# A change to a kernel

A Trainium2 kernel in Tile. Each change is traced through the code before it is run; then its result is given, and at the end why.

## The inputs

From the reference program:

~~~python
D_MODEL = 2048
BATCH = 1
SEQ = 512
DEPTH = 2
N_META = 16
CHUNK = 128
SUB = 16
EPS = 1e-6
RET_HEADS = 8
RET_DK = 128
RET_DV = 256
RET_QK = RET_HEADS * RET_DK
RET_W = RET_HEADS * RET_DV
ROPE_BASE = 10000.0
S5_W = 1024
S5_GH = 16
S5_G = S5_W // S5_GH
S5_P = 64
DT_MIN = 1e-3
DT_MAX = 1e-1
GLA_HEADS = 4
GLA_DK = 256
GLA_DV = 512
GLA_QK = GLA_HEADS * GLA_DK
GLA_W = GLA_HEADS * GLA_DV
GLA_RANK = 16
GLA_TAU = 16.0
IN_AB = 2 * RET_QK + 2 * RET_W + 2 * S5_W
OUT_AB = RET_W + S5_W
IN_C = 2 * GLA_QK + 2 * GLA_W + GLA_RANK
N_EVEN = (DEPTH + 1) // 2
N_ODD = DEPTH // 2
kernel_name = "hybrid_retention_s5_gla_meta"
_drawn_inputs = setup_inputs
def setup_inputs(seed: int = 0) -> dict:
    key = jax.random.key(seed)
    ks = jax.random.split(key, 24)
    f32 = jnp.float32
    def nrm(k, shape, scale):
        return jax.random.normal(k, shape, f32) * scale
    return {
        "x": nrm(ks[0], (BATCH, SEQ, D_MODEL), 1.0),
        "meta": nrm(ks[1], (N_META, D_MODEL), 1.0),
        "norm_ab_w": 1.0 + nrm(ks[2], (N_EVEN, D_MODEL), 0.02),
        "w_in_ab": nrm(ks[3], (N_EVEN, D_MODEL, IN_AB), D_MODEL ** -0.5),
        "ret_norm_w": 1.0 + nrm(ks[4], (N_EVEN, RET_W), 0.02),
        "s5_lam_re": -0.5 + nrm(ks[5], (N_EVEN, S5_G, S5_P), 0.01),
        "s5_lam_im": math.pi * jnp.arange(S5_P, dtype=f32) + nrm(ks[6], (N_EVEN, S5_G, S5_P), 0.01),
        "s5_log_dt": jax.random.uniform(ks[7], (N_EVEN, S5_G), f32, math.log(DT_MIN), math.log(DT_MAX)),
        "s5_b_re": nrm(ks[8], (N_EVEN, S5_G, S5_P, S5_GH), (2 * S5_GH) ** -0.5),
        "s5_b_im": nrm(ks[9], (N_EVEN, S5_G, S5_P, S5_GH), (2 * S5_GH) ** -0.5),
        "s5_c_re": nrm(ks[10], (N_EVEN, S5_G, S5_GH, S5_P), S5_P ** -0.5),
        "s5_c_im": nrm(ks[11], (N_EVEN, S5_G, S5_GH, S5_P), S5_P ** -0.5),
        "s5_d": nrm(ks[12], (N_EVEN, S5_W), 1.0),
        "s5_w_glu": nrm(ks[13], (N_EVEN, S5_W, S5_W), S5_W ** -0.5),
        "w_out_ab": nrm(ks[14], (N_EVEN, OUT_AB, D_MODEL), OUT_AB ** -0.5),
        "norm_c_w": 1.0 + nrm(ks[15], (N_ODD, D_MODEL), 0.02),
        "w_in_c": nrm(ks[16], (N_ODD, D_MODEL, IN_C), D_MODEL ** -0.5),
        "gla_w_gate": nrm(ks[17], (N_ODD, GLA_RANK, GLA_QK), GLA_RANK ** -0.5),
        "gla_b_gate": nrm(ks[18], (N_ODD, GLA_QK), 0.1),
        "gla_norm_w": 1.0 + nrm(ks[19], (N_ODD, GLA_W), 0.02),
        "w_out_c": nrm(ks[20], (N_ODD, GLA_W, D_MODEL), GLA_W ** -0.5),
        "final_norm_w": 1.0 + nrm(ks[21], (D_MODEL,), 0.02),
    }
def setup_inputs(seed=0):
    import zlib
    import numpy as np
    out = dict(_drawn_inputs(seed))
    spreads = {}
    factors = {'ret_norm_w': 5.05,
     's5_lam_re': 64.0,
     's5_lam_im': 38.4,
     's5_log_dt': 38.736,
     's5_b_re': 54.208,
     's5_b_im': 53.624,
     's5_c_re': 54.256,
     's5_c_im': 54.384,
     'norm_c_w': 2.833,
     'gla_b_gate': 2.754,
     'gla_norm_w': 18.443,
     'final_norm_w': 7.649}
    for name, (base, spread) in spreads.items():
        noise = np.random.default_rng([zlib.crc32(name.encode()), seed]).standard_normal(out[name].shape)
        drawn = base * np.exp(spread * noise) if base else spread * noise
        out[name] = __import__('jax').numpy.asarray(drawn.astype(out[name].dtype))
    for name, factor in factors.items():
        out[name] = (out[name] * factor).astype(out[name].dtype)
    return out
~~~

## The kernel

This version passes the check below. Parts that the changes do not touch are left out, as marked.

~~~python
import math
from contextlib import ExitStack
import numpy as np
import concourse.bass as bass
import concourse.tile as tile
from concourse import mybir
from concourse._compat import with_exitstack
F32 = mybir.dt.float32
F32R = mybir.dt.float32r
I32 = mybir.dt.int32
AF = mybir.ActivationFunctionType
ALU = mybir.AluOpType
AX = mybir.AxisListType
PSUM = bass.MemoryType.PSUM
DRAM = bass.MemoryType.DRAM
P = 128
D = 2048
KT = D // P
META = 16
SEQ = 512
L = META + SEQ
HALF = L // 2
NCH = SEQ // P
EPS = 1e-6
RH, RDK, RDV = 8, 128, 256
GH, GDK, GDV = 4, 256, 512
NG, GC, NP = 64, 16, 64
T = 8
NC8 = L // T
NPAIR = NG // 2
C_Q, C_K, C_V, C_ZA, C_U, C_ZB = 0, 1024, 2048, 4096, 6144, 7168
D_Q, D_K, D_V, D_Z, D_G = 0, 1024, 2048, 4096, 6144
MAGIC = 12582912.0
def host_tables():
    f = np.float32
    pos = np.arange(L, dtype=f)
    inv = np.power(f(10000.0), -np.arange(0, RDK, 2, dtype=f) / f(RDK)).astype(f)
    ang = (pos[:, None] * inv[None, :]).astype(f).astype(np.float64)
    c, s = np.cos(ang).T, np.sin(ang).T
    rope_c = np.concatenate([c, c], 0)
    rope_s = np.concatenate([-s, s], 0)
    lg = np.log1p(-np.exp2(-5.0 - np.arange(RH)))
    i = np.arange(P)
    qdec = np.exp(lg[:, None] * (i + 1.0))
    qdec = np.broadcast_to(qdec.reshape(1, RH * P), (P, RH * P))
    sc = RDK ** -0.5
    kinv = np.exp(-lg[None, :] * (i[:, None] + 1.0)) * sc
    kdec = np.exp(lg[None, :] * (P - 1.0 - i[:, None])) * sc
    kdecm = np.exp(lg[None, :] * (META - 1.0 - i[:, None])) * sc
    causal = (i[:, None] <= i[None, :]).astype(f)
    cst0 = np.concatenate([rope_c, rope_s, qdec, kinv, kdec, kdecm, causal], 1)
    ident = np.eye(P)
    hmask = (np.arange(GC)[None, :] == (i % GC)[:, None])
    levels = []
    for sz in (64, 32, 16, 8, 4, 2, 1):
        col = []
        for b in range(P // (2 * sz)):
            for u in range(sz):
                m = (i // (2 * sz) == b) & (i % (2 * sz) < sz)
                col.append(m)
        levels.append(np.stack(col, 1))
    cst1 = np.concatenate(levels + [np.eye(P)], 1)
    cst = np.concatenate([ident, hmask], 1)
    return {k: np.ascontiguousarray(v.astype(f)) for k, v in dict(cst=cst, cst0=cst0, cst1=cst1).items()}
@with_exitstack
def tile_hybrid(ctx: ExitStack, tc: tile.TileContext, d: dict, out: bass.AP, dbg=None):
    nc = tc.nc
    V, A, PE, G = nc.vector, nc.scalar, nc.tensor, nc.gpsimd
    SCE = G
    dma = nc.sync.dma_start
    dma2 = nc.sync.dma_start
    dmab = nc.gpsimd.dma_start
    es = ctx.enter_context
    cpool = es(tc.tile_pool(name="cpool", bufs=1, side="left"))
    wpool = es(tc.tile_pool(name="wpool", bufs=3, side="left"))
    xpool = es(tc.tile_pool(name="xpool", bufs=1, side="left"))
    dpool = es(tc.tile_pool(name="dpool", bufs=1, space=DRAM))
    psm = es(tc.tile_pool(name="psm", bufs=2, space=PSUM))
    psx = es(tc.tile_pool(name="psx", bufs=4, space=PSUM))
    def mx(name):
        return psx.tile([P, 512], F32, name=name, tag="mx")
    def tap(key, src, row0=None, n=None):
        if dbg is not None and key in dbg:
            dst = dbg[key]
            dma(dst if row0 is None else dst[row0:row0 + n], src)
    cst = cpool.tile([P, P + GC], F32, name="cst")
    ident = cst[:, :P]
    hmask = cst[:, P:P + GC]
    vrows = cpool.tile([104, P], F32, name="vrows")
    vec_src = [("norm_ab_w", 16), ("ret_norm_w", 16), ("norm_c_w", 16), ("gla_norm_w", 16),
               ("final_norm_w", 16), ("s5_d", 8), ("gla_b_gate", 8)]
    voff, r0 = {}, 0
    for nm, n in vec_src:
        src = d[nm]
        if len(src.shape) == 2:
            src = src.rearrange("o n -> (o n)")
        dmab(vrows[r0:r0 + n], src.rearrange("(k p) -> k p", p=P))
        voff[nm] = r0
        r0 += n
    NV = r0
    wv = cpool.tile([P, NV], F32, name="wv")
    def vec(nm, k):
        return wv[:, voff[nm] + k:voff[nm] + k + 1]
    rb = cpool.tile([P, L], F32, name="rb")
    def rsqrt(pool, ms, shape, np_, tag):
        v = pool.tile(shape, F32, name="rs_v", tag=tag + "v")
        V.tensor_scalar(v[:np_], ms, EPS, None, op0=ALU.add)
        y = pool.tile(shape, F32, name="rs_y", tag=tag + "y", bufs=2)
        V.tensor_scalar(y.bitcast(I32)[:np_], v.bitcast(I32)[:np_], -0.5, 1597463007.0, op0=ALU.mult, op1=ALU.add)
        for _ in range(3):
            t = pool.tile(shape, F32, name="rs_t", tag=tag + "t")
            V.scalar_tensor_tensor(t[:np_], y[:np_], -0.5, y[:np_], op0=ALU.mult, op1=ALU.mult)
            V.tensor_tensor(t[:np_], t[:np_], v[:np_], op=ALU.mult)
            y2 = pool.tile(shape, F32, name="rs_y", tag=tag + "y", bufs=2)
            V.scalar_tensor_tensor(y2[:np_], t[:np_], 1.5, y[:np_], op0=ALU.add, op1=ALU.mult)
            y = y2
        return y
    WPRI = 3000
    def panel_steps(res, wsrc, row0, col, xs, tok0=0, x0=None, cols=P):
        nk = len(xs)
        n = (L - tok0) // 2
        x0 = tok0 if x0 is None else x0
        acc = psm.tile([P, 2, 512], F32, name="acc", tag="mm")
        CK = 4
        def load(kc):
            with tc.high_priority(offset=WPRI):
                wr = wpool.tile([P, CK, P], F32, name="wr")
                r = row0 + kc * CK * P
                dma(wr[:, :, :cols], wsrc[r:r + CK * P, col:col + cols].rearrange("(k p) m -> p k m", p=P))
                wh = wpool.tile([P, CK, P], F32R, name="wh")
                wl = wpool.tile([P, CK, P], F32R, name="wl")
                if cols < P:
                    G.memset(wh.bitcast(F32), 0.0)
                    G.memset(wl.bitcast(F32), 0.0)
                A.copy(wh[:, :, :cols], wr[:, :, :cols])
                V.tensor_tensor(wl[:, :, :cols], wr[:, :, :cols], wh.bitcast(F32)[:, :, :cols], op=ALU.subtract)
            return wh, wl
        for kc in range(nk // CK):
            wh, wl = load(kc)
            for k in range(CK):
                kk = kc * CK + k
                xh, xl = xs[kk]
                for pi, (a, b) in enumerate(((wh, xh), (wh, xl), (wl, xh))):
                    for hf in range(2):
                        PE.matmul(acc[:, hf, :n], a[:, k, :], b[:, x0 + hf * n:x0 + (hf + 1) * n],
                                  start=(kk == 0 and pi == 0), stop=(kk == nk - 1 and pi == 2))
            yield
        res.append(acc[:, :, :n])
    def panel(*a, **kw):
        res = []
        for _ in panel_steps(res, *a, **kw):
            pass
        return res[0]
    def panel_pair(a, b):
        res = [], []
        for _ in zip(panel_steps(res[0], *a), panel_steps(res[1], *b), strict=True):
            pass
        return res[0][0], res[1][0]
    def early():
        return tc.high_priority(offset=WPRI)
    def halves(ap):
        return ap.rearrange("p (a b) -> p a b", a=2)
    xhl = [(xpool.tile([P, L], F32R, name=f"xh{k}"), xpool.tile([P, L], F32R, name=f"xl{k}")) for k in range(KT)]
    xT_d = dpool.tile([KT, P, L], F32, name="xT_d")
    NB = 6
    TB = L // NB
    r0a_cm = tc.tile_pool(name="r0a", bufs=1, side="right")
    r0a = r0a_cm.__enter__()
    cst0 = r0a.tile([P, 2 * L + RH * P + 3 * RH + P], F32, name="cst0")
    o0 = 2 * L
    ropc, rops = cst0[:, :L], cst0[:, L:2 * L]
    qdec = cst0[:, o0:o0 + RH * P].rearrange("p (h i) -> p h i", h=RH)
    o0 += RH * P
    kinv, kdec, kdecm = (cst0[:, o0 + j * RH:o0 + (j + 1) * RH] for j in range(3))
    causal = cst0[:, o0 + 3 * RH:o0 + 3 * RH + P]
    p0_cm = tc.tile_pool(name="p0", bufs=1, side="left")
    p0 = p0_cm.__enter__()
    xt = [p0.tile([TB, D], F32, name="xt", tag="xt", bufs=6) for t in range(NB)]
    NS = 2
    with tc.high_priority(offset=10 * WPRI):
        dma(cst, d["cst"])
        for q in range(NS):
            cs_ = slice(q * (D // NS), (q + 1) * (D // NS))
            for t in range(NB):
                if t == 0:
                    dma(xt[t][0:META, cs_], d["meta"][:, cs_])
                    dma(xt[t][META:TB, cs_], d["x"][0, 0:TB - META, cs_])
                else:
                    dma(xt[t][:, cs_], d["x"][0, t * TB - META:(t + 1) * TB - META, cs_])
    dma(cst0, d["cst0"])
    pv = mx("pv")
    PE.transpose(pv[:, :NV], vrows[:NV], ident[:NV, :NV])
    V.tensor_copy(wv, pv[:, :NV])
    ssq = cpool.tile([TB, NB], F32, name="ssq")
    for k in range(KT):
        for hf in range(2):
            pt = mx("pt")
            for j in range(3):
                PE.transpose(pt[:, j * TB:(j + 1) * TB], xt[hf * 3 + j][:, k * P:(k + 1) * P], ident[:TB, :TB])
            sl = slice(hf * HALF, (hf + 1) * HALF)
            xh, xl = xhl[k]
            A.activation(xh[:, sl], pt[:, :HALF], AF.Copy, scale=vec("norm_ab_w", k))
            V.scalar_tensor_tensor(xl[:, sl], pt[:, :HALF], vec("norm_ab_w", k), xh.bitcast(F32)[:, sl],
                                   op0=ALU.mult, op1=ALU.subtract)
            raw = p0.tile([P, HALF], F32, name="raw", tag="raw", bufs=8)
            if hf:
                V.tensor_copy(raw, pt[:, :HALF])
            else:
                A.copy(raw, pt[:, :HALF])
            dmab(xT_d[k, :, sl], raw)
    for t in range(NB):
        junk = p0.tile([TB, D], F32, name="junk", tag="junk", bufs=2)
        if t % 2:
            V.scalar_tensor_tensor(junk, xt[t], 1.0, xt[t], op0=ALU.mult, op1=ALU.mult, accum_out=ssq[:, t:t + 1])
        else:
            A.activation(junk, xt[t], AF.Square, accum_out=ssq[:, t:t + 1])
    V.tensor_scalar(ssq, ssq, 1.0 / D, None, op0=ALU.mult)
    rs = rsqrt(cpool, ssq, [TB, NB], TB, "rs0")
    pr = [mx("pr0"), mx("pr1")]
    for t in range(NB):
        rsb = p0.tile([TB, P], F32, name="rsb", tag="rsb", bufs=2)
        V.tensor_copy(rsb, rs[:, t:t + 1].to_broadcast([TB, P]))
        PE.matmul(pr[t // 3][:, (t % 3) * TB:(t % 3 + 1) * TB], rsb, ident[:TB, :TB], start=True, stop=True)
    for hf in range(2):
        V.tensor_copy(rb[:, hf * HALF:(hf + 1) * HALF], pr[hf][:, :HALF])
    p0_cm.__exit__(None, None, None)
    s5p_cm = tc.tile_pool(name="s5p", bufs=1, side="left")
    s5p = s5p_cm.__enter__()
    sb_cm = tc.tile_pool(name="sb", bufs=1, side="left")
    sb = sb_cm.__enter__()
    s5a_cm = tc.tile_pool(name="s5a", bufs=1, side="left")
    s5a = s5a_cm.__enter__()
    rbh = halves(rb)
    V.tensor_tensor(ropc, ropc, rb, op=ALU.mult)
    V.tensor_tensor(rops, rops, rb, op=ALU.mult)
    w_in = d["w_in_ab"][0]
    w_out = d["w_out_ab"][0]
    u_d = dpool.tile([NG * GC, T, NC8], F32, name="u_d")
    k_d = dpool.tile([NG * GC, T * GC], F32, name="k_d")
    y_d = dpool.tile([8, P, 8, NC8], F32, name="y_d")
    ca_d = dpool.tile([8, 2, P, 4, T * GC], F32, name="ca_d")
    x_d = dpool.tile([8, P, 2, 4, NC8], F32, name="x_d")
    yg_d = dpool.tile([8, P, L], F32, name="yg_d")
    U = s5a.tile([P, NG, NC8], F32, name="U")
    St = s5a.tile([P, 2, NPAIR, NC8], F32, name="St")
    def u_out(m, acc):
        ut = r0a.tile([P, T, NC8], F32, name="ut", tag="vf", bufs=3)
        with early():
            for hf in range(2):
                V.tensor_tensor(ut[:, :, hf * 33:(hf + 1) * 33].rearrange("p t c -> p c t"),
                                acc[:, hf, :].rearrange("p (c t) -> p c t", t=T),
                                rb[:, hf * HALF:(hf + 1) * HALF].rearrange("p (c t) -> p c t", t=T), op=ALU.mult)
            dma(u_d[m * P:(m + 1) * P], ut)
        if m % 4 == 3:
            gs = slice((m - 3) * 8, (m + 1) * 8)
            for t in range(T):
                dmab(U[t * GC:(t + 1) * GC, gs],
                     u_d[(m - 3) * P:(m + 1) * P, t, :].rearrange("(g h) c -> h g c", h=GC))
    a0, a1 = panel_pair((w_in, 0, C_U, xhl), (w_in, 0, C_U + P, xhl))
    u_out(0, a0)
    u_out(1, a1)
    af = sb.tile([P, 4, NPAIR], F32, name="af")
    pw = sb.tile([P, T + 1, 2, NPAIR], F32, name="pw")
    A2 = s5p.tile([P, 2, 2, NPAIR], F32, name="A2")
    bb = [sb.tile([P, NPAIR, GC], F32, name=f"bb{j}") for j in range(2)]
    CT = [sb.tile([P, NPAIR, GC], F32, name=f"CT{j}") for j in range(2)]
    NQ = 32
    cnt = [0]
    def sm(shape=None, dt=F32):
        cnt[0] += 1
        return sd.tile(shape or [NQ, P], dt, name="z", tag="z", bufs=12)
    sd_cm = tc.tile_pool(name="sd", bufs=1, side="right")
    sd = sd_cm.__enter__()
    lr = sd.tile([NQ, P], F32, name="lr")
    li = sd.tile([NQ, P], F32, name="li")
    ld = sd.tile([NQ, 2], F32, name="ld")
    dma(lr, d["s5_lam_re"][0].rearrange("(r g) p -> r (g p)", g=2))
    dma(li, d["s5_lam_im"][0].rearrange("(r g) p -> r (g p)", g=2))
    dma(ld, d["s5_log_dt"][0].rearrange("(r g) -> r g", g=2))
    def ts(o, i, s1, s2, op0, op1=None):
        if op1 is None:
            V.tensor_scalar(o, i, s1, None, op0=op0)
        else:
            V.tensor_scalar(o, i, s1, s2, op0=op0, op1=op1)
    def tt(o, a, b, op):
        V.tensor_tensor(o, a, b, op=op)
    def stt(o, a, s, b, op0, op1):
        V.scalar_tensor_tensor(o, a, s, b, op0=op0, op1=op1)
    def dexp(o, x, shape):
        xc, n, r, p, n1, n2 = (sm(shape) for _ in range(6))
        ts(xc, x, 89.0, -104.0, ALU.min, ALU.max)
        ts(n, xc, 1.4426950408889634, MAGIC, ALU.mult, ALU.add)
        ts(n, n, MAGIC, None, ALU.subtract)
        stt(r, n, -0.693145751953125, xc, ALU.mult, ALU.add)
        stt(r, n, -1.42860682030941723e-6, r, ALU.mult, ALU.add)
        ts(p, r, 1.0 / 5040, None, ALU.mult)
        for c in (720, 120, 24, 6, 2, 1):
            stt(p, p, 1.0 / c, r, ALU.add, ALU.mult)
        ts(p, p, 1.0, None, ALU.add)
        ts(n1, n, 0.5, MAGIC, ALU.mult, ALU.add)
        ts(n1, n1, MAGIC, None, ALU.subtract)
        tt(n2, n, n1, ALU.subtract)
        for q in (n1, n2):
            e = sm(shape, I32)
            ts(e, q, 127.0, 8388608.0, ALU.add, ALU.mult)
            tt(p if q is n1 else o, p, e.bitcast(F32), ALU.mult)
    dt = sm([NQ, 2])
    dexp(dt, ld, [NQ, 2])
    dtb = dt.unsqueeze(2).to_broadcast([NQ, 2, NP])
    def v2(ap):
        return ap.rearrange("r (g p) -> r g p", g=2)
    mag, th = sd.tile([NQ, P], F32, name="mag"), sm()
    tmp = sm()
    tt(v2(tmp), v2(lr), dtb, ALU.mult)
    tt(v2(th), v2(li), dtb, ALU.mult)
    tr = sd.tile([NQ, P], F32, name="tr")
    n = sm()
    ts(n, th, 0.15915494309189535, MAGIC, ALU.mult, ALU.add)
    ts(n, n, MAGIC, None, ALU.subtract)
    stt(tr, n, -6.28125, th, ALU.mult, ALU.add)
    stt(tr, n, -0.0019350051879882812, tr, ALU.mult, ALU.add)
    stt(tr, n, -3.0199157395e-7, tr, ALU.mult, ALU.add)
    ts(tr, tr, 3.1415925, -3.1415925, ALU.min, ALU.max)
    dexp(mag, tmp, [NQ, P])
    sn, hs = sd.tile([NQ, P], F32, name="sn"), sd.tile([NQ, P], F32, name="hs")
    A.activation(sn, tr, AF.Sin)
    A.activation(hs, tr, AF.Sin, scale=0.5)
    abf = sd.tile([NQ, 4, P], F32, name="abf")
    are, aim, fre, fim = (abf[:, j, :] for j in range(4))
    cs = sm()
    stt(cs, hs, -2.0, hs, ALU.mult, ALU.mult)
    ts(cs, cs, 1.0, None, ALU.add)
    tt(are, mag, cs, ALU.mult)
    tt(aim, mag, sn, ALU.mult)
    den, t1, t2, nr = sm(), sm(), sm(), sm()
    tt(den, lr, lr, ALU.mult)
    tt(t1, li, li, ALU.mult)
    tt(den, den, t1, ALU.add)
    V.reciprocal(den, den)
    ts(nr, are, 1.0, None, ALU.subtract)
    tt(t1, nr, lr, ALU.mult)
    tt(t2, aim, li, ALU.mult)
    tt(t1, t1, t2, ALU.add)
    tt(fre, t1, den, ALU.mult)
    t1, t2 = sm(), sm()
    tt(t1, aim, lr, ALU.mult)
    tt(t2, nr, li, ALU.mult)
    tt(t1, t1, t2, ALU.subtract)
    tt(fim, t1, den, ALU.mult)
    pa = mx("pa")
    for j in range(4):
        PE.transpose(pa[:, j * NQ:(j + 1) * NQ], abf[:, j, :], ident[:NQ, :NQ])
    V.tensor_copy(af, pa[:, :4 * NQ].rearrange("p (j r) -> p j r", j=4))
    V.memset(pw[:, 0, 0, :], 1.0)
    V.memset(pw[:, 0, 1, :], 0.0)
    V.tensor_copy(pw[:, 1], af[:, 0:2])
    def cmul(dst, a, b, n):
        bb = [b[:, j:j + 1, :].to_broadcast([P, n, NPAIR]) if n > 1 else b[:, j:j + 1, :] for j in range(2)]
        for j in range(2):
            q = sd.tile([P, 4, NPAIR], F32, name="cm", tag="cm", bufs=2)[:, :n]
            tt(q, a[:, :, 1, :], bb[1 - j], ALU.mult)
            tt(dst[:, :, j, :], a[:, :, 0, :], bb[j], ALU.mult)
            tt(dst[:, :, j, :], dst[:, :, j, :], q, ALU.add if j else ALU.subtract)
    cmul(pw[:, 2:3], pw[:, 1:2], pw[:, 1], 1)
    cmul(pw[:, 3:5], pw[:, 1:3], pw[:, 2], 2)
    cmul(pw[:, 5:9], pw[:, 1:5], pw[:, 4], 4)
    for j in range(2):
        V.tensor_copy(A2[:, 0, j], pw[:, T, 0])
    ts(A2[:, 1, 0], pw[:, T, 1], -1.0, None, ALU.mult)
    V.tensor_copy(A2[:, 1, 1], pw[:, T, 1])
    bt = [sd.tile([P, NPAIR, GC], F32, name="bt", tag="tmp", bufs=3) for j in range(2)]
    for j, nm in enumerate(("s5_b_re", "s5_b_im")):
        for g in range(2):
            dma2(bt[j][g * NP:(g + 1) * NP], d[nm][0].rearrange("(r g) p h -> g p r h", g=2)[g])
    frb = af[:, 2, :].unsqueeze(2).to_broadcast([P, NPAIR, GC])
    fib = af[:, 3, :].unsqueeze(2).to_broadcast([P, NPAIR, GC])
    for j in range(2):
        q = sd.tile([P, NPAIR, GC], F32, name="bq", tag="tmp", bufs=3)
        tt(q, bt[1 - j], fib, ALU.mult)
        tt(bb[j], bt[j], frb, ALU.mult)
        tt(bb[j], bb[j], q, ALU.add if j else ALU.subtract)
    for j, nm in enumerate(("s5_c_re", "s5_c_im")):
        csrc = d[nm][0].rearrange("(m g) h p -> m (g h) p", g=8)
        for mg in range(2):
            cl = sd.tile([P, 4, 2, NP], F32, name="cl", tag="tmp", bufs=3)
            dma2(cl[:, :, 0, :], csrc[mg * 4:mg * 4 + 4].rearrange("m q p -> q m p"))
            A.copy(cl[:, :, 1, :], cl[:, :, 0, :])
            pc = mx("pc")
            for m4 in range(4):
                PE.transpose(pc[:, m4 * P:(m4 + 1) * P], cl[:, m4].rearrange("p a b -> p (a b)"), ident)
            for g in range(2):
                src = pc.rearrange("p (r g h) -> p r g h", g=2, h=GC)
                A.copy(CT[j][g * NP:(g + 1) * NP, mg * 16:(mg + 1) * 16, :], src[g * NP:(g + 1) * NP, :, g, :])
    sd_cm.__exit__(None, None, None)
    s1_cm = tc.tile_pool(name="s1", bufs=1, side="right")
    s1 = s1_cm.__enter__()
    def pwv(j, ps_):
        v = pw[:, 0:T, j, ps_][:, ::-1, :]
        return v.rearrange("p n r -> p r n").unsqueeze(3).to_broadcast([P, 4, T, GC])
    PT = {}
    for b4 in range(8):
        ps_ = slice(b4 * 4, b4 * 4 + 4)
        for j in range(2):
            o = s1.tile([P, 4, T, GC], F32, name="p1", tag="big", bufs=3)
            q = s1.tile([P, 4, T, GC], F32, name="p1q", tag="tmp", bufs=1)
            bv = [bb[i][:, ps_, :].unsqueeze(2).to_broadcast([P, 4, T, GC]) for i in range(2)]
            tt(q, bv[1], pwv(1 - j, ps_), ALU.mult)
            tt(o, bv[0], pwv(j, ps_), ALU.mult)
            tt(o, o, q, ALU.add if j else ALU.subtract)
            pp = mx("pp")
            for r in range(4):
                PE.transpose(pp[:, r * P:(r + 1) * P], o[:, r].rearrange("p t h -> p (t h)"), ident)
            w = s1.tile([P, 4, P], F32, name="P1T", tag="P1T", bufs=16)
            A.copy(w, pp.rearrange("p (r q) -> p r q", r=4))
# ... lines 415 to 427 left out
    r0b_cm = tc.tile_pool(name="r0b", bufs=1, side="right")
    r0b = r0b_cm.__enter__()
    for c in range(1, NC8 - 1):
        prev = St[:, :, :, c - 1]
        q1 = s5p.tile([P, 2, NPAIR], F32, name="sc1", tag="sc", bufs=4)
        q2 = s5p.tile([P, 2, NPAIR], F32, name="sc2", tag="sc", bufs=4)
# ... lines 434 to 437 left out
    sk_cm = tc.tile_pool(name="sk", bufs=1, side="right")
    sk = sk_cm.__enter__()
    bbD = [[sk.tile([P, 4, 2, GC], F32, name=f"bbD{i}{j}") for j in range(2)] for i in range(2)]
# ... lines 441 to 443 left out
    for b4 in range(8):
        ps_ = slice(b4 * 4, b4 * 4 + 4)
        CA = []
        for j in range(2):
            o = sk.tile([P, 4, T + 1, GC], F32, name="CA", tag="CA", bufs=4)
            q = sk.tile([P, 4, T + 1, GC], F32, name="CAq", tag="tmp", bufs=1)
# ... lines 450 to 471 left out
        kt = sk.tile([P, T * GC], F32, name="kt", tag="kt", bufs=2)
        A.copy(kt, pk[:, :P])
        stt(kt[:, :GC], hmask, vec("s5_d", b4), pk[:, :GC], ALU.mult, ALU.add)
        dma2(k_d[b4 * P:(b4 + 1) * P], kt)
    sk_cm.__exit__(None, None, None)
    s2_cm = tc.tile_pool(name="s2", bufs=1, side="right")
    s2 = s2_cm.__enter__()
    NP3 = 2
    P3 = [s2.tile([P, 8, T * GC], F32, name=f"P3{j}") for j in range(NP3)]
    for q in P3:
        V.memset(q, 0.0)
    def s5_out():
        for b4 in range(8):
            ps_ = slice(b4 * 4, b4 * 4 + 4)
            dmab(x_d[b4].rearrange("q j r c -> q j (r c)"), St[:, :, ps_, :].rearrange("p j r c -> p j (r c)"))
        for b4 in range(8):
            p3 = P3[b4 % NP3]
# ... lines 489 to 491 left out
            ca = s2.tile([P, 2, 4, T * GC], F32, name="ca", tag="ca", bufs=NP3)
            xs = s2.tile([P, 2, 4, NC8], F32, name="xs", tag="xs", bufs=NP3)
# ... lines 494 to 496 left out
            for j in range(2):
                dmab(xs[j * NP:(j + 1) * NP].rearrange("p g r c -> p g (r c)"),
                     x_d[b4].rearrange("(g p) j r c -> j p g (r c)", g=2)[j])
            Y = s2.tile([P, 8, NC8], F32, name="Y", tag="Y", bufs=2)
# ... lines 501 to 507 left out
            for g in range(2):
                A.copy(Y.rearrange("p (r g) c -> p r g c", g=2)[:, :, g, :],
                       py[g][:, :4 * NC8].rearrange("p (r c) -> p r c", r=4))
            dmab(y_d[b4], Y)
    def out_proj(wsrc, row0, os, tok0=0, x0=0, after=None):
        for m in range(KT):
            acc = panel(wsrc, row0, m * P, os, tok0=tok0, x0=x0)
            hv = halves(h[m][:, tok0:])
            with early():
                tt(hv, acc, hv, ALU.add)
            if after is not None:
                after(m)
    def split(pool, src, n, tag, bufs, scale=None):
        oh = pool.tile([P, n], F32R, name="oh", tag=tag + "h", bufs=bufs)
        ol = pool.tile([P, n], F32R, name="ol", tag=tag + "l", bufs=bufs)
        A.copy(oh, src)
        tt(ol, src, oh.bitcast(F32), ALU.subtract)
        return oh, ol
    NF1 = 8
    def s5_gelu():
        for m in range(8):
            yt = fpool.tile([P, T, NC8], F32, name="yt", tag="f", bufs=NF1)
            for t in range(T):
                dma(yt[:, t, :], y_d[m, t * GC:(t + 1) * GC].rearrange("h g c -> g h c"))
            yg = fpool.tile([P, L], F32, name="yg", tag="f", bufs=NF1)
            A.activation(yg.rearrange("p (c t) -> p c t", t=T), yt.rearrange("p t c -> p c t"), AF.Gelu_apprx_tanh)
            dma(yg_d[m], yg)
    def rope(col, decay=None):
        acc = panel(w_in, 0, col, xhl)
        q = r0a.tile([P, L], F32, name="q", tag="qk", bufs=3)
        sw = r0a.tile([P, L], F32, name="sw", tag="vf", bufs=3)
# ... lines 539 to 544 left out
        if decay is not None:
            tt(q[:, :META], q[:, :META], decay[:, :META], ALU.mult)
            qc = q[:, META:].rearrange("p (c i) -> p c i", c=NCH)
            tt(qc, qc, decay.unsqueeze(1).to_broadcast([P, NCH, P]), ALU.mult)
        return q
    def toks(c):
        return slice(META + c * P, META + (c + 1) * P)
    lg = np.log1p(-np.exp2(-5.0 - np.arange(RH)))
    def ret_panels(hd):
        k_ = rope(C_K + hd * RDK)
        q_ = rope(C_Q + hd * RDK, qdec[:, hd, :])
        vt = r0b.tile([P, NCH, RDV], F32, name="vt", tag="vt", bufs=1)
        vtm = r0b.tile([META, RDV], F32, name="vtm", tag="vtm", bufs=1)
        for j in range(2):
            acc = panel(w_in, 0, C_V + hd * RDV + j * P, xhl)
            vf = r0a.tile([P, L], F32, name="vf", tag="vf", bufs=3)
# ... lines 561 to 563 left out
            for c in range(NCH):
                PE.transpose(pt[:, c * P:(c + 1) * P], vf[:, toks(c)], ident)
            A.copy(vt[:, :, j * P:(j + 1) * P], pt.rearrange("p (c f) -> p c f", c=NCH))
            pm = mx("pvm")
            PE.transpose(pm[:META, :P], vf[:, :META], ident)
            A.copy(vtm[:, j * P:(j + 1) * P], pm[:META, :P])
        sz = []
        for j in range(2):
            acc = panel(w_in, 0, C_ZA + hd * RDV + j * P, xhl)
            z = r0b.tile([P, L], F32, name="sz", tag="sz", bufs=3)
# ... lines 574 to 576 left out
            sz.append(z)
        return k_, q_, vt, vtm, sz
    def ret_mix(hd, k_, q_, vt, vtm, sz):
        kw = r0b.tile([P, NCH - 1, P], F32, name="kw", tag="kw", bufs=1)
        kwm = r0b.tile([META, P], F32, name="kwm", tag="kwm", bufs=1)
        pt = mx("pkt")
        for c in range(NCH - 1):
            PE.transpose(pt[:, c * P:(c + 1) * P], k_[:, toks(c)], ident)
        PE.transpose(pt[:META, 3 * P:4 * P], k_[:, :META], ident)
        A.activation(kw, pt[:, :3 * P].rearrange("p (c f) -> p c f", c=3), AF.Copy, scale=kdec[:, hd:hd + 1])
        A.activation(kwm, pt[:META, 3 * P:], AF.Copy, scale=kdecm[:META, hd:hd + 1])
        st = r0b.tile([P, NCH, P], F32, name="st", tag="st", bufs=2)
        stm = r0b.tile([META, META], F32, name="stm", tag="stm", bufs=1)
# ... lines 590 to 597 left out
        on = r0b.tile([P, NCH, RDV], F32, name="on", tag="on", bufs=1)
        onm = r0b.tile([META, RDV], F32, name="onm", tag="onm", bufs=1)
        sq = r0b.tile([P, NCH + 1], F32, name="sq", tag="sq", bufs=2)
# ... lines 601 to 604 left out
        S = None
        for c in range(NCH):
# ... lines 607 to 611 left out
            S2 = r0b.tile([P, RDV], F32, name="S", tag="S", bufs=2)
# ... lines 613 to 616 left out
            S = S2
# ... lines 618 to 621 left out
        jk = r0b.tile([P, RDV], F32, name="jk", tag="jk", bufs=1)
# ... lines 623 to 629 left out
        ts(onm, onm, rs[:META, NCH:], None, ALU.mult)
        return on, onm, sz
    def ret_fin(hd, O, on, onm, sz):
        for j in range(2):
            pt, pm = mx("pot"), mx("pom2")
            for c in range(NCH):
                PE.transpose(pt[:, c * P:(c + 1) * P], on[:, c, j * P:(j + 1) * P], ident)
            PE.transpose(pm[:, :META], onm[:, j * P:(j + 1) * P], ident[:META, :META])
            of = r0a.tile([P, L], F32, name="of", tag="vf", bufs=3)
            w_ = vec("ret_norm_w", hd * 2 + j)
            stt(of[:, META:], pt, w_, sz[j][:, META:], ALU.mult, ALU.mult)
            stt(of[:, :META], pm[:, :META], w_, sz[j][:, :META], ALU.mult, ALU.mult)
            tap("oaT", of, (hd * 2 + j) * P, P)
            O.append(split(opool, of, L, "O", 4))
# ... lines 644 to 653 left out
    hpool = es(tc.tile_pool(name="hpool", bufs=1, side="left"))
    h = []
    for k in range(KT):
        t = hpool.tile([P, L], F32, name=f"h{k}")
        dma(t, xT_d[k])
        h.append(t)
    opool_cm = tc.tile_pool(name="opool", bufs=1, side="left")
    opool = opool_cm.__enter__()
    fpool_cm = tc.tile_pool(name="fpool", bufs=1, side="left")
    fpool = fpool_cm.__enter__()
    O = []
    ret_fin(0, O, *m_0)
    cur = p_1
    for hd in range(1, RH):
# ... lines 668 to 671 left out
        if hd % 2 == 1 and hd < RH - 1:
            out_proj(w_out, (hd - 1) * RDV, O)
            O = []
# ... lines 675 to 679 left out
    r1p_cm = tc.tile_pool(name="r1p", bufs=1, side="right", reuse_waits="tile")
    r1p = r1p_cm.__enter__()
    yhl = []
    for m in range(8):
        yg = fpool.tile([P, L], F32, name="yg", tag="f", bufs=NF1)
        dma(yg, yg_d[m])
        yhl.append(split(r1p, yg, L, "y", 8))
    def glu(grp):
        res = []
        for m4 in range(4):
            m = grp * 4 + m4
            acc = panel(w_in, 0, C_ZB + m * P, xhl)
            z = fpool.tile([P, L], F32, name="zb", tag="f", bufs=NF1)
# ... lines 693 to 696 left out
        for m4 in range(4):
# ... lines 698 to 700 left out
            sg = fpool.tile([P, L], F32, name="sg", tag="f", bufs=NF1)
# ... lines 702 to 707 left out
            tap("obT", z, m * P, P)
        return res
    ob = glu(0)
    out_proj(*pend)
    O = [split(opool, z, L, "O", 4) for z in ob]
    ob = glu(1)
    out_proj(w_out, RDV * RH, O)
    O = [split(r1p, z, L, "O", 4) for z in ob]
    nw = None
    sqa = hpool.tile([P, L], F32, name="sqa")
    def finish(m):
        xh, xl = xhl[m]
        w_ = vec("norm_c_w", m)
        A.activation(xh, h[m], AF.Copy, scale=w_)
        stt(xl, h[m], w_, xh.bitcast(F32), ALU.mult, ALU.subtract)
        if m == 0:
            A.activation(sqa, h[m], AF.Square)
        else:
            s = fpool.tile([P, L], F32, name="s", tag="f", bufs=NF1)
            A.activation(s, h[m], AF.Square)
            G.tensor_tensor(sqa, sqa, s, op=ALU.add)
        tap("h1T", h[m], m * P, P)
# ... lines 730 to 733 left out
    if dbg is not None and dbg.get("stop") == "l0":
        return
    w_in = d["w_in_c"][0]
    w_out = d["w_out_c"][0]
    glow = hpool.tile([16, L], F32, name="glow")
    one = hpool.tile([P, 1], F32, name="one")
# ... lines 740 to 742 left out
    sq = hpool.tile([P, NCH + 1], F32, name="sq1")
# ... lines 744 to 750 left out
    gz_cm = tc.tile_pool(name="gz", bufs=1, side="right", reuse_waits="tile")
    gz = gz_cm.__enter__()
    rsb = gz.tile([P, NCH + 1, P], F32, name="rsb")
    V.tensor_copy(rsb, rs.unsqueeze(2).to_broadcast([P, NCH + 1, P]))
    pr, prm = mx("pr"), mx("prm")
    for c in range(NCH):
        PE.matmul(pr[:, c * P:(c + 1) * P], rsb[:, c, :], ident, start=True, stop=True)
    PE.matmul(prm[:, :META], rsb[:META, NCH, :], ident[:META, :META], start=True, stop=True)
    A.copy(rb[:, META:], pr)
    A.copy(rb[:, :META], prm[:, :META])
# ... lines 761 to 763 left out
    gp = es(tc.tile_pool(name="gp", bufs=1, side="right", reuse_waits="tile"))
    NL = 7
    cst1 = gp.tile([P, NL * 64 + P], F32, name="cst1")
# ... lines 767 to 769 left out
    def gt(name, tag, bufs, shape=None):
        return gp.tile(shape or [P, L], F32, name=name, tag=tag, bufs=bufs)
    rbm = halves(rb[:, META:])
    outstage = None
    for hd in range(GH):
# ... lines 775 to 777 left out
        for j in range(2):
# ... lines 779 to 782 left out
            for hf in range(2):
                sl = slice(hf * HALF, (hf + 1) * HALF)
                PE.matmul(px[hf][:, :HALF], wg[:, j * P:(j + 1) * P], glow[:, sl], start=True, stop=True)
                A.activation(e[:, sl], px[hf][:, :HALF], AF.Abs, bias=vec("gla_b_gate", f))
                ts(la[:, sl], px[hf][:, :HALF], vec("gla_b_gate", f), 0.0, ALU.add, ALU.min)
            A.activation(e, e, AF.Exp, scale=-1.0)
            A.activation(e, e, AF.Ln, bias=1.0)
# ... lines 790 to 829 left out
        def place(sz, lv, ps):
            nb = 64 // sz
            o = st.rearrange("p (c b two s) -> p c b two s", c=NCH, two=2, s=sz)[:, :, :, 1, :]
            m_ = lmask[lv].rearrange("p (b s) -> p b s", s=sz).unsqueeze(1).to_broadcast([P, NCH, nb, sz])
            V.copy_predicated(o, m_, ps[:, :NCH * 64].rearrange("p (c b s) -> p c b s", c=NCH, s=sz))
# ... lines 835 to 861 left out
        NK = META + (NCH - 1) * P
        for j in range(2):
# ... lines 864 to 875 left out
            for c in range(NCH - 1):
                PE.transpose(pt[:, c * P:(c + 1) * P], e[:, toks(c)], ident)
            PE.transpose(pt[:META, 3 * P:], e[:, :META], ident)
            A.copy(kwt[:, :, j * P:(j + 1) * P], pt[:, :3 * P].rearrange("p (c f) -> p c f", c=3))
            A.copy(kwm[:, j * P:(j + 1) * P], pt[:META, 3 * P:])
# ... lines 881 to 885 left out
        for j in range(4):
# ... lines 887 to 891 left out
            for c in range(NCH):
                PE.transpose(pt[:, c * P:(c + 1) * P], vf[:, toks(c)], ident)
            PE.transpose(pm[:META, :P], vf[:, :META], ident)
            A.copy(vt[:, :, j * P:(j + 1) * P], pt.rearrange("p (c f) -> p c f", c=NCH))
            A.copy(vtm[:, j * P:(j + 1) * P], pm[:META, :P])
# ... lines 897 to 905 left out
        S = []
# ... lines 907 to 935 left out
        O = []
        for j in range(4):
            pt = mx("pot")
            for c in range(NCH):
                PE.transpose(pt[:, c * P:(c + 1) * P], on[c][:, j * P:(j + 1) * P], ident)
            of = gt("of", "tmp", 9, [P, SEQ])
            stt(of, pt, vec("gla_norm_w", hd * 4 + j), zs[j], ALU.mult, ALU.mult)
            tap("ogT", of, (hd * 4 + j) * P, P)
            oh = gp.tile([P, SEQ], F32R, name="oh", tag="O", bufs=8)
            ol = gp.tile([P, SEQ], F32R, name="ol", tag="O", bufs=8)
# ... lines 946 to 949 left out
    ob = [gp.tile([P, D], F32, name=f"ob{c}", tag=f"ob{c}") for c in range(0)]
    def last(m):
        hv = h[m][:, META:]
        if m == 0:
            A.activation(sqa[:, META:], hv, AF.Square)
        else:
            s = gt("s", "tmp", 9, [P, SEQ])
            A.activation(s, hv, AF.Square)
            tt(sqa[:, META:], sqa[:, META:], s, ALU.add)
        A.activation(hv, hv, AF.Copy, scale=vec("final_norm_w", m))
    out_proj(w_out, (GH - 1) * GDV, outstage, tok0=META, after=last)
    pq = mx("pq")
# ... lines 962 to 966 left out
    for c in range(NCH):
        for f4 in range(4):
            pt = mx("pf")
            for f in range(4):
                PE.transpose(pt[:, f * P:(f + 1) * P], h[f4 * 4 + f][:, toks(c)], ident)
            o = gt("o", "tmp", 9, [P, 512])
            if f4 % 2:
# ... lines 974 to 977 left out
_INS = ["x", "meta", "norm_ab_w", "w_in_ab", "ret_norm_w", "s5_lam_re", "s5_lam_im", "s5_log_dt",
        "s5_b_re", "s5_b_im", "s5_c_re", "s5_c_im", "s5_d", "s5_w_glu", "w_out_ab",
        "norm_c_w", "w_in_c", "gla_w_gate", "gla_b_gate", "gla_norm_w", "w_out_c", "final_norm_w"]
def kernel(**inputs):
    import concourse.bacc as _bacc
# ... lines 983 to 987 left out
    for name, a in data.items():
        arrays[f"in_{name}_dram"] = a
        args[name] = nc.dram_tensor(f"in_{name}_dram", a.shape, mybir.dt.from_np(a.dtype), kind="ExternalInput").ap()
    out = nc.dram_tensor("out_dram", (1, SEQ, D), F32, kind="ExternalOutput").ap()
    with tile.TileContext(nc) as tc:
        tile_hybrid(tc, args, out)
    r = _run(nc, [arrays], core_ids=[0])
    return r.results[0]["out_dram"]
~~~

## The check

Each version is built for the chip and then run in the instruction-level simulator with its race detector on. The run must end, and the outputs must be finite and agree with the reference within bounds. A version can fail by a data race, a semaphore race, a deadlock, NaN or inf, wrong values, a read of memory that it has not written, or a refusal by the build. The simulator fills memory that was never written with NaN and refuses most reads of bytes that still belong to an earlier tile. Tile gives a tile its slot at its first write; tiles of one tag take their slots in the order in which the code first writes them, while other ready work may be reordered; a deadlock over slots is found when the kernel is built.

## Change 1, to the kernel above

~~~diff
--- before.py
+++ after.py
@@ -86,20 +86,13 @@
     cst = cpool.tile([P, P + GC], F32, name="cst")
     ident = cst[:, :P]
     hmask = cst[:, P:P + GC]
-    vrows = cpool.tile([104, P], F32, name="vrows")
-    vec_src = [("norm_ab_w", 16), ("ret_norm_w", 16), ("norm_c_w", 16), ("gla_norm_w", 16),
-               ("final_norm_w", 16), ("s5_d", 8), ("gla_b_gate", 8)]
-    voff, r0 = {}, 0
-    for nm, n in vec_src:
-        src = d[nm]
-        if len(src.shape) == 2:
-            src = src.rearrange("o n -> (o n)")
-        dmab(vrows[r0:r0 + n], src.rearrange("(k p) -> k p", p=P))
-        voff[nm] = r0
-        r0 += n
-    NV = r0
+    NV = 88
+    voff = {}
+    wv0 = cpool.tile([P, KT], F32, name="wv0")
     wv = cpool.tile([P, NV], F32, name="wv")
     def vec(nm, k):
+        if nm == "norm_ab_w":
+            return wv0[:, k:k + 1]
         return wv[:, voff[nm] + k:voff[nm] + k + 1]
     rb = cpool.tile([P, L], F32, name="rb")
     def rsqrt(pool, ms, shape, np_, tag):
@@ -175,6 +168,19 @@
     causal = cst0[:, o0 + 3 * RH:o0 + 3 * RH + P]
     p0_cm = tc.tile_pool(name="p0", bufs=1, side="left")
     p0 = p0_cm.__enter__()
+    vrow0 = p0.tile([KT, P], F32, name="vrow0")
+    A.dma_start(vrow0, d["norm_ab_w"].rearrange("o (k p) -> (o k) p", p=P))
+    vrows = p0.tile([88, P], F32, name="vrows")
+    vec_src = [("ret_norm_w", 16), ("norm_c_w", 16), ("gla_norm_w", 16),
+               ("final_norm_w", 16), ("s5_d", 8), ("gla_b_gate", 8)]
+    r0 = 0
+    for nm, n in vec_src:
+        src = d[nm]
+        if len(src.shape) == 2:
+            src = src.rearrange("o n -> (o n)")
+        dmab(vrows[r0:r0 + n], src.rearrange("(k p) -> k p", p=P))
+        voff[nm] = r0
+        r0 += n
     xt = [p0.tile([TB, D], F32, name="xt", tag="xt", bufs=6) for t in range(NB)]
     NS = 2
     with tc.high_priority(offset=10 * WPRI):
@@ -189,8 +195,8 @@
                     dma(xt[t][:, cs_], d["x"][0, t * TB - META:(t + 1) * TB - META, cs_])
     dma(cst0, d["cst0"])
     pv = mx("pv")
-    PE.transpose(pv[:, :NV], vrows[:NV], ident[:NV, :NV])
-    V.tensor_copy(wv, pv[:, :NV])
+    PE.transpose(pv[:, :KT], vrow0, ident[:KT, :KT])
+    V.tensor_copy(wv0, pv[:, :KT])
     ssq = cpool.tile([TB, NB], F32, name="ssq")
     for k in range(KT):
         for hf in range(2):
@@ -208,6 +214,9 @@
             else:
                 A.copy(raw, pt[:, :HALF])
             dmab(xT_d[k, :, sl], raw)
+    pv = mx("pv")
+    PE.transpose(pv[:, :NV], vrows[:NV], ident[:NV, :NV])
+    V.tensor_copy(wv, pv[:, :NV])
     for t in range(NB):
         junk = p0.tile([TB, D], F32, name="junk", tag="junk", bufs=2)
         if t % 2:
~~~

### Trace

1. The diff, hunk by hunk.
 - Hunk 1: removes the `vrows` tile [104, P] from `cpool` with its seven loads; sets `NV = 88`, an empty `voff`, a new `wv0` [P, 16] in `cpool`; `wv` shrinks from 104 to 88 columns; `vec` returns `wv0` columns for `norm_ab_w`.
 - Hunk 2: in `p0` adds `vrow0` [16, P], loaded by `A.dma_start`, and `vrows` [88, P], loaded by six `dmab` calls; fills `voff`.
 - Hunk 3: the first `pv` now transposes `vrow0` into 16 columns and is copied to `wv0`.
 - Hunk 4: after the transpose loop a second `pv` (tag "mx") transposes `vrows` and is copied to `wv`.

2. Row counts. `vec_src` lists 16, 16, 16, 16, 8, 8. Offsets: `ret_norm_w` 0, `norm_c_w` 16, `gla_norm_w` 32, `final_norm_w` 48, `s5_d` 64, `gla_b_gate` 72; r0 ends at 80. The constant says `NV = 88`. The old list had 16 more for `norm_ab_w`: 16·5 + 8·2 = 96, and `NV = r0` was 96, while the tile had 104 rows of which `vrows[:NV]` read only 96. So the new count should be 80, and 88 looks like 104 − 16.

   The sizes need a check against the inputs. `ret_norm_w` has RET_W = 8·256 = 2048, 16 rows. `norm_c_w` has 2048, 16 rows. `gla_norm_w` has GLA_W = 4·512 = 2048, 16 rows. `final_norm_w` has 2048, 16 rows. `s5_d` has S5_W = 1024, 8 rows. `gla_b_gate` has GLA_QK = 1024, 8 rows. The sum is 64 + 16 = 80. No entry is larger than its listed n, and each load writes `vrows[r0:r0 + n]`.

3. Are rows 80 to 87 of `vrows` written by anything else? The tile is made by `vrows = p0.tile([88, P], F32, name="vrows")`. Its only writers in the diff are the six `dmab(vrows[r0:r0 + n], ...)` calls. First trip: rows 0:16. Middle trip, `final_norm_w`: rows 48:64. Last trip, `gla_b_gate`: rows 72:80. No memset is printed, and the code between the tile and its reader is printed in full. Rows 80:88 stay unwritten.

4. Who reads them? `PE.transpose(pv[:, :NV], vrows[:NV], ident[:NV, :NV])` with NV = 88 reads `vrows[:88]`, all 88 partitions, 128 columns each. So the PE reads 8 partitions × 512 bytes that no instruction wrote. In the old code `vrows[:96]` was fully written, and the 8 spare rows were never touched.

   What do these bytes hold? The simulator fills unwritten memory with NaN, and refuses most reads of bytes that still belong to an earlier tile. `p0` is a left-side pool opened after `cpool`, `wpool` and `xpool`; no earlier left pool has been closed before it, so its bytes are fresh and hold the NaN fill. `vrows` sits in its own slot, since its tag is its own name.

5. How does the effect travel? The Trainium skill's tensor engine page describes a transpose as a matmul with identity, `out = in.T @ identity`, so the contraction runs over the 88 partitions. If that sum is evaluated as products, each output column j gets the sum over k of in[k, p]·ident[k, j]; for k in 80:88 that is NaN·0 = NaN, and every column of `wv` would be NaN. If the transpose passes data through, only columns 80:88 of `wv` hold NaN, and no `vec` call reads them: the highest index is `gla_b_gate` at 72 + 7 = 79. In either case the read of unwritten bytes comes first, at this instruction, and `V.tensor_copy(wv, pv[:, :NV])` then reads columns 80:88, which hold NaN. The question is whether the check names it as the read or as NaN. The read of never-written memory is the root event, and it precedes any result.

6. Legality of the `A.dma_start`. `d["norm_ab_w"]` has shape (1, 2048); `rearrange("o (k p) -> (o k) p", p=P)` gives [16, 128], matching `vrow0` [16, 128]. It is issued on the ScalarE queue as HWDGE, plain copy and no cast, which the DMA page allows. `KT` is 16.

7. The first `pv`. `vrow0` is fully written, and `ident[:16, :16]` comes from `cst`, loaded before the read in the code. Output is `pv[:, :16]`, 128 partitions × 16 columns in one bank; `V.tensor_copy(wv0, pv[:, :KT])` has equal shapes. Readers in the loop, `vec("norm_ab_w", k)` with k from 0 to 15, get `wv0[:, k:k + 1]`. This stays within the 16 columns.

8. Early readers of `wv`. In the transpose loop only `norm_ab_w` is used, through `wv0`. The next uses, `vec("s5_d", b4)`, `vec("ret_norm_w", ...)` and the rest, appear after the second `pv` in the code. Columns 0:80 under the new offsets match the rows loaded. `voff` is filled before any call that looks up in it. This order holds.

9. The second `pv` and pool pressure. `psx` has four slots for tag "mx", and each `pt` of the loop is released after its readers, with `pv` first written after the last `pt`. Nothing it needs waits on a later "mx" tile. No cycle appears.

10. Space. `cpool` loses 512 bytes for `vrows` and some of `wv`, and gains 64; `p0` gains two tiles of 512 bytes per partition. The growth is under 1 KiB per partition inside `p0`, and the total cannot be formed here from the printed lines alone, though `p0` has `xt` 6·8 KiB, `raw` 8·1056 bytes and `junk` 2·8 KiB.

11. Lifetime of `p0`. `vrows` and `vrow0` are last read by the two transposes, before `p0_cm.__exit__`; later pools reusing those bytes wait on the releases that Tile generates. Nothing after the exit names either tile.

12. Weighing. The fault is certain on every schedule: `NV = 88` against 80 loaded rows makes `PE.transpose` read eight partitions of `vrows` that nothing wrote. It is met early, before any output. NaN in `pv` follows from that same read, so the likely alternative label is NaN, below the read itself. No other hunk shows a fault. The forecast is a read of never-written memory.

Verdict before the run: it reads memory that it has not written, or goes out of bounds (chance of passing: 4 in 100).

### Result

The version produced NaN or inf.

~~~text
NonfiniteError: pv_439 has 1024 nan elements, 9.090909090909092%
~~~

## Trying a fix

Steps 2 to 5 found this fault. In `pv_439`, 1024 NaN elements are 128 partitions × 8 columns, and 9.09 percent is 8 of `NV = 88`: columns 80 to 87, from the unloaded rows of `vrows`. The repair must set the count to the 80 loaded rows.

~~~diff
--- before.py
+++ after.py
@@ -87,5 +87,5 @@
     ident = cst[:, :P]
     hmask = cst[:, P:P + GC]
-    NV = 88
+    NV = 80
     voff = {}
     wv0 = cpool.tile([P, KT], F32, name="wv0")
@@ -171,5 +171,5 @@
     vrow0 = p0.tile([KT, P], F32, name="vrow0")
     A.dma_start(vrow0, d["norm_ab_w"].rearrange("o (k p) -> (o k) p", p=P))
-    vrows = p0.tile([88, P], F32, name="vrows")
+    vrows = p0.tile([NV, P], F32, name="vrows")
     vec_src = [("ret_norm_w", 16), ("norm_c_w", 16), ("gla_norm_w", 16),
                ("final_norm_w", 16), ("s5_d", 8), ("gla_b_gate", 8)]
~~~

With `NV = 80` the second transpose reads only rows that the six loads write, and its 80 columns fill `wv` whole; the highest lookup is column 79. The tile and the identity slice shrink with it, so space does not grow and no instruction is added. The failing version already built and reached the simulator. What remains is a second fault hidden behind the NaN, such as a race around the moved loads, which looks unlikely. Chance of passing: 93 in 100.

The patched version passed the check.

The run confirms that 80 rows and an 80-column `wv` close the fault, and that the moved loads and the split transpose pass the check; the patched version was not run on a chip. The patch cures the fault by keeping the read to loaded rows and gives up no part of the change. The resized `vrows` was not tested alone; `NV = 80` already bounds every printed read of it. No other printed place needs mending.

## Why change 1 failed

The deciding rule, that memory never written holds NaN, comes from the check's description. A tile's declared height writes nothing; rows that were never written hold NaN, and here the transpose carried it into `pv`. Before the change `NV = r0` kept the read to those rows, although `vrows` was taller.

For a chip the effect is unclear. No printed `vec` call is seen to reach beyond column 79, though the line that sets `f` for `gla_b_gate` is left out, and the patched version passed with a `wv` that ends there; so garbage passed through to its own column would be harmless. The Trainium skill's tensor engine page gives `out = in.T @ identity`, and whether stale non-finite rows would spread into the other columns on silicon is not run.

The trace in hindsight. Steps 2 to 4 decided it: 80 rows loaded, 88 read. The true cause was reached, but step 12 forecast "a read of never-written memory" and put NaN below it, while the checker reported NaN in `pv`.

Step 1 is false in "`wv` shrinks from 104 to 88 columns": the old `NV = r0` was 96, as step 2 itself counts. Step 10 is false in "under 1 KiB per partition inside `p0`": two tiles of 512 bytes make exactly 1 KiB.

Step 5 left open products against pass-through. The NaN count settles pass-through in the simulator, since products would have made the whole of `pv` NaN. It also bears out step 4's NaN fill.

To carry over. When a list of packed rows is split and a computed count such as `NV = r0` becomes a literal, re-add the loaded rows and compare them with every slice that reads the tile; a tile's declared height is not the number of rows written.
